# A change to a kernel

A Trainium2 kernel in raw Bass. Each change is traced through the code before it is run; then its result is given, and at the end why.

## The inputs

From the reference program:

~~~python
D_MODEL = 1024
BATCH = 1
SEQ = 1024
DEPTH = 1
GRID_W = 64
CTX_LEN = 256
N_MOD = 6
DIFF_HEADS = 4
DIFF_DH = 64
DIFF_VD = 2 * DIFF_DH
ATTN_WIDTH = DIFF_HEADS * DIFF_VD
HY_WIDTH = D_MODEL - ATTN_WIDTH
HY_ORDER = 2
HY_DIRS = 2
HY_EMB_DIM = 33
HY_BANDS = (HY_EMB_DIM - 1) // 2
HY_FILTER_ORDER = 64
HY_DECAY_TARGET = 1e-2
HY_FAST_DECAY_PCT = 0.3
HY_SLOW_DECAY_PCT = 1.5
Q_COLS = DIFF_HEADS * 2 * DIFF_DH
K_COLS = Q_COLS
V_COLS = ATTN_WIDTH
HY_COLS = (HY_ORDER + 1) * HY_WIDTH
IN_COLS = Q_COLS + K_COLS + V_COLS + HY_COLS
MIX_WIDTH = ATTN_WIDTH + HY_WIDTH
D_FF = 2816
SHORT_CONV = 3
ROPE_BASE = 10000.0
QBLOCK = 128
EPS = 1e-6
F32 = jnp.float32
CHUNK = 64
LEFT_CHUNKS = 8
HEAD_DIM = 64
N_HEADS_A = 8
N_HEADS_B = 8
WIDTH_A = N_HEADS_A * HEAD_DIM
WIDTH_B = N_HEADS_B * HEAD_DIM
MAX_REL = 128
N_REL = 2 * MAX_REL + 1
QUERY_BLOCK = 128
CONV_WIDTH = 3
IN_WIDTH = 3 * WIDTH_A + 3 * WIDTH_B + 2 * D_MODEL
_drawn_inputs = setup_inputs
def setup_inputs(seed=0):
    out = dict(first_inputs(seed))
    for name, value in second_inputs(seed + 1).items():
        if name != "x":
            out[name + "_2"] = value
    return out
def setup_inputs(seed=0):
    import zlib
    import numpy as np
    out = dict(_drawn_inputs(seed))
    spreads = {}
    factors = {'b_mod': 3.11,
     'norm_mix': 8.0,
     'norm_ffn': 8.0,
     'lam_q1': 8.0,
     'lam_k1': 8.0,
     'lam_q2': 5.138,
     'lam_k2': 22.221,
     'subln': 8.0,
     'hy_conv_b': 5.324,
     'hy_freq': 8.0,
     'hy_norm': 8.0,
     'ffn_conv_b': 8.0,
     'norm1_g_2': 5.795,
     'q_norm_g_2': 8.0,
     'k_norm_g_2': 8.0,
     'rel_bias_2': 6.343,
     'norm2_g_2': 3.804,
     'ffn_conv_b_2': 7.855}
    for name, (base, spread) in spreads.items():
        noise = np.random.default_rng([zlib.crc32(name.encode()), seed]).standard_normal(out[name].shape)
        drawn = base * np.exp(spread * noise) if base else spread * noise
        out[name] = __import__('jax').numpy.asarray(drawn.astype(out[name].dtype))
    for name, factor in factors.items():
        out[name] = (out[name] * factor).astype(out[name].dtype)
    return out
~~~

## The kernel

This version passes the check below. Parts that the changes do not touch are left out, as marked.

~~~python
from contextlib import ExitStack
import math
import numpy as np
import concourse.bass as bass
from concourse import mybir
F32 = mybir.dt.float32
F32R = mybir.dt.float32r
ALU = mybir.AluOpType
ACT = mybir.ActivationFunctionType
AX = mybir.AxisListType
S, D, C = 1024, 1024, 256
DFF = 2816
NF = DFF // 128
# ... lines 14 to 17 left out
LAM_INIT = 0.8 - 0.6 * math.exp(0.0)
SMALL = [("c", 8), ("c_ctx", 8), ("b_mod", 48), ("norm_mix", 8), ("norm_ffn", 8), ("subln", 1),
         ("hy_conv_w", 36), ("hy_conv_b", 12), ("hy_norm", 4), ("hy_skip", 8),
         ("ffn_conv_w", 3 * NF), ("ffn_conv_b", NF), ("final_norm", 8), ("norm1_g_2", 8),
         ("q_norm_g_2", 1), ("k_norm_g_2", 1), ("norm2_g_2", 8), ("ffn_conv_w_2", 6 * NF),
         ("ffn_conv_b_2", 2 * NF), ("hy_b1", 1), ("hy_b2", 1), ("hy_b3", 1), ("hy_freq", 1),
         ("lam_q1", 1), ("lam_k1", 1), ("lam_q2", 1), ("lam_k2", 1)]
SOFF = {}
_o = 0
for _n, _c in SMALL:
    SOFF[_n] = _o
    _o += _c
NSMALL = _o
SETS = {"wmod": 48, "wqkv": 12, "whyp": 12, "wout": 8, "up": 2 * NF, "down": NF,
        "proj2": 40, "br": 8, "wout2": 8, "up2": 2 * NF, "down2": NF,
# ... lines 33 to 50 stand in the diff
    for i in range(12):
        out.append(("whyp", i))
        one()
    while rest:
        one()
    for _ in range(2):
        out += [("dfwd", i) for i in range(8)] + [("dinv", i) for i in range(8)]
    out += [("wout", i) for i in range(8)]
    def ffn(up, down):
        h = NF // 2
        for fh in range(2):
            for f in range(fh * h, fh * h + h):
                out.append((up, f))
                out.append((up, NF + f))
# ... lines 65 to 71 left out
def build(nc, A, OUT):
    with ExitStack() as ctx:
        _build(nc, A, OUT, ctx)
def _build(nc, A, OUT, ctx):
    def sem(name):
        return ctx.enter_context(nc.semaphore(name))
    class Queue:
# ... lines 79 to 81 left out
        def wait(self, *toks):
            for s, v in flat(toks):
                if self.seen.get(id(s), 0) < v:
                    self.seen[id(s)] = v
                    self.e.wait_ge(s, v)
        def __call__(self, f, *toks, sig=True):
            self.wait(*toks)
            ins = f(self.e)
            self.k = self.k + 1
            if sig:
# ... lines 92 to 94 left out
        def here(self):
            return (self.sem, self.n)
# ... lines 97 to 106 left out
    pool, sp = Queue("pool", nc.gpsimd), Queue("sp", nc.sync)
    dma_n = {}
    dma_s = {}
    def dma(eng, key, dst, src, *toks):
        if key not in dma_s:
            dma_s[key], dma_n[key] = sem("d_" + key), 0
        if dma_n[key]:
            eng.wait((dma_s[key], dma_n[key]))
        eng.wait(*toks)
        dma_n[key] += 16
        eng.e.dma_start(dst, src).then_inc(dma_s[key], 16)
        return (dma_s[key], dma_n[key])
    def fence():
        PH.append((pe.k,act.k,dve.k))
        toks = [q.here() for q in (pe, act, dve, pool) if q.n] + [(dma_s[k], dma_n[k]) for k in dma_s if not k.startswith("raw")]
        for q in (act, dve, pool):
            q.wait(*toks)
    def sbx(stack, name, shape, dt=F32):
        return stack.enter_context(nc.sbuf_tensor(name, shape, dt))
    H = sbx(ctx, "H", [128, 2, 8, 1024], F32R)
    HL = sbx(ctx, "HL", [128, NH, 2, 1024], F32R)
    RAW = sbx(ctx, "RAW", [128, NR, 1024])
    small = sbx(ctx, "small", [128, NSMALL])
    ident = sbx(ctx, "ident", [128, 128])
    ones = sbx(ctx, "ones", [128, 128])
    modx = sbx(ctx, "modx", [128, 48])
    modc = sbx(ctx, "modc", [128, 16])
    gsc = sbx(ctx, "gsc", [128, 40])
    lamb = sbx(ctx, "lamb", [128, 8])
    PS = ctx.enter_context(nc.psum_tensor("PS", [128, 8, 512], F32))
    def scr(name, shape):
        return nc.dram_tensor(name, shape, F32, kind="Internal").ap()
    d_K = scr("scr_K", [16, 128, 1024])
    d_q = scr("scr_q", [4, 128, 1024])
    d_k = scr("scr_k", [4, 128, 1280])
    d_v = scr("scr_v", [10, 128, 512])
# ... lines 143 to 147 left out
    def sm(name, i=0, p=128):
        return small[0:p, SOFF[name] + i:SOFF[name] + i + 1]
    t_small = [dma(sp, "c0", small[:, :], A["small"][:, :]), dma(sp, "c1", ident[:, :], A["ident"][:, :])]
    t_ones = dve(lambda e: e.memset(ones[:, :], 1.0))
    sched = schedule()
    class Stream:
# ... lines 154 to 160 left out
        def pump(self):
            while self.nd < len(sched) and (self.nd < NR or self.raw_free[self.nd - NR] is not None):
                j = self.nd
                name, k = sched[j]
                src = A["w_" + name][k]
                self.load[j] = dma(sp, f"raw{j % NR}", RAW[:, j % NR, :], src, self.raw_free[j - NR] if j >= NR else None)
                self.nd += 1
            while self.ns < len(sched) and self.ns <= self.i + LA and self.ns < self.nd:
                j = self.ns
                if sched[j][0] == "wmod":
                    self.ns += 1
                    continue
                m = self.nsplit
                if m >= NH and (m - NH >= len(self.hl_free)):
                    break
                w = self.hl_free[m - NH] if m >= NH else None
                r, h = RAW[:, j % NR, :], HL[:, m % NH]
                t1 = act(lambda e, r=r, h=h: e.activation(h[:, 0, :], r, ACT.Copy), self.load[j], w)
                t2 = dve(lambda e, r=r, h=h: e.tensor_tensor(h[:, 1, :], r, h[:, 0, :].bitcast(F32), ALU.subtract),
                         self.load[j], w, t1)
                self.split[j] = [t1, t2]
                self.hl_slot[j] = m % NH
                self.raw_free[j] = [t1, t2]
                self.nsplit += 1
                self.ns += 1
                while self.nd < len(sched) and (self.nd < NR or self.raw_free[self.nd - NR] is not None):
                    q = self.nd
                    name, k = sched[q]
                    self.load[q] = dma(sp, f"raw{q % NR}", RAW[:, q % NR, :], A["w_" + name][k],
                                       self.raw_free[q - NR] if q >= NR else None)
                    self.nd += 1
        def take(self, name, k):
            assert sched[self.i] == (name, k), (sched[self.i], name, k)
            self.pump()
            j = self.i
            if name == "wmod":
                assert j in self.load
                return RAW[:, j % NR, :], self.load[j]
            return HL[:, self.hl_slot[j]], self.split[j]
        def done(self, tok):
            j = self.i
            if sched[j][0] == "wmod":
                self.raw_free[j] = [tok]
            else:
                self.hl_free.append([tok])
            self.i += 1
            self.pump()
    W = Stream()
    def mm(out, l, r, start, stop, toks=(), sig=False, grp=False):
        pe.k += (l.dtype == F32)
        return pe(lambda e: e.matmul(out, l, r, start=start, stop=stop, skip_group_check=grp), toks, sig=sig)
    def tr(out, x, toks=(), sig=False):
        return pe(lambda e: e.transpose(out, x, ident[:, :]), toks, sig=sig)
    bank = [None] * 8
    def mm3(out, lh, ll, rh, rl, first, last, toks=(), sig=False):
        mm(out, lh, rh, first, False, toks)
        mm(out, lh, rl, False, False)
        return mm(out, ll, rh, False, last, sig=sig)
    pair = [0]
    npair = [4]
    def next_pair():
        p = pair[0] % npair[0]
        pair[0] += 1
        return 2 * p
    def gemm_unit(unit, utok, rhs_h, rhs_l, rtok, nk=8, halves=2, width=512, koff=0):
        b = next_pair()
        for h in range(halves):
            o = PS[:, b + h, 0:width]
            for k in range(nk):
                w = slice((koff + k) * 128, (koff + k + 1) * 128)
                t = mm3(o, unit[:, 0, w], unit[:, 1, w], rhs_h(k, h), rhs_l(k, h), k == 0, k == nk - 1,
                        [utok, rtok[k], bank[b + h]], sig=(k == nk - 1))
        return b, t
    def Hh(k, h):
        return H[:, 0, k, h * 512:(h + 1) * 512]
    def Hl(k, h):
        return H[:, 1, k, h * 512:(h + 1) * 512]
    def two(b):
        return PS[:, b:b + 2, :].rearrange("p a n -> p (a n)")
    def split_to(hi, lo, src, toks, free=None):
# ... lines 241 to 330 stand in the diff
    cc = small[:, SOFF["c"]:SOFF["c"] + 16]
    t1 = act(lambda e: e.activation(sg[:, :], cc, ACT.Silu), t_small)
    tcs = [dve(lambda e, i=i: e.tensor_copy(csl[:, :, i], sg[:, 8 * i:8 * i + 8]), t1) for i in range(2)]
    tl = [dve(lambda e, i=i: e.tensor_tensor(lt[:, i:i + 1], sm(f"lam_q{i + 1}", 0, 64), sm(f"lam_k{i + 1}", 0, 64), ALU.mult), t_small) for i in range(2)]
    t = mm(PS[:, 6, 0:2], ones[0:64, :], lt[:, :], True, True, [tl, t_ones, bank[6]], sig=True)
    t = act(lambda e: e.activation(lamb[:, 0:2], PS[:, 6, 0:2], ACT.Exp), t)
    bank[6] = t
    t = dve(lambda e: e.tensor_tensor(lamb[:, 2:3], lamb[:, 1:2], lamb[:, 0:1], ALU.subtract), t)
    t_lam = dve(lambda e: e.tensor_scalar(lamb[:, 3:4], lamb[:, 2:3], LAM_INIT, None, ALU.subtract), t)
    t_sub = dve(lambda e: e.tensor_scalar(lamb[:, 4:5], sm("subln"), 1.0 - LAM_INIT, None, ALU.mult), t_small)
    def mod_unit(j):
        u, ut = W.take("wmod", j)
        for k in range(8):
            t = mm(PS[:, 7, 2 * j:2 * j + 2], u[:, k * 128:(k + 1) * 128], csl[:, k, :], k == 0, k == 7,
# ... lines 345 to 361 stand in the diff
            w = min(512, width - h)
            t = mm(PS[:, b + h // 512, 0:w], ones[:, :], acc[:, h:h + w], True, True, [toks, t_ones, bank[b + h // 512]], sig=True)
        src = two(b)[:, 0:width]
        t = dve(lambda e: e.tensor_scalar(R[:, 0:width], src, scale, EPS, ALU.mult, ALU.add), t)
# ... lines 366 to 371 stand in the diff
    v_ = sbx(heads, "v1", [128, 2, 10, 128])
    free_head = [None, None]
    tld = {}
    def load_head(h, *toks):
        s = h % 2
        w = [free_head[s], toks]
        tld[h] = [dma(pool, f"hq{s}", q_[0:64, s, 0, :], d_q[h][0:64], w), dma(pool, f"hr{s}", q_[64:128, s, 1, :], d_q[h][64:128], w),
                  dma(pool, f"hk{s}", k_[:, s, :], d_k[h], w),
                  dma(pool, f"hv{s}", v_[:, s], d_v[:, :, h * 128:(h + 1) * 128].rearrange("t p n -> p t n"), w), t_qz]
    with ExitStack() as g:
# ... lines 382 to 423 stand in the diff
            i = evn[0] % 6
            evn[0] += 1
            return i
        rest = list(range(16, 48))
        def one_mod():
            if rest:
                return mod_unit(rest.pop(0))
        def values(hsrc_h, hsrc_l, htok, ntile, name, first, dst, more):
            for u_ in range(4):
                u, ut = W.take(name, first + u_)
                for i in range(ntile):
                    for k in range(2):
                        kt = 2 * u_ + k
                        w = slice(k * 512, (k + 1) * 512)
                        t = mm3(PS[:, i, :], hsrc_h(kt, i), hsrc_l(kt, i), u[:, 0, w], u[:, 1, w], kt == 0, kt == 7,
                                [ut, htok[kt], bank[i]], sig=(k == 1))
                W.done(t)
                if more:
                    more()
            for i in range(ntile):
                s = evs()
                if i % 2:
                    te = act(lambda e, s=s, i=i: e.activation(ev[:, s, 0:512], PS[:, i, :], ACT.Copy), t, evf[s])
                else:
# ... lines 448 to 455 stand in the diff
            if upto > a:
                t = dve(lambda e, a=a: e.tensor_tensor(modx[:, a:upto], mv[:, 0, a:upto], small[:, b0 + a:b0 + upto], ALU.add), pe.here())
# ... lines 458 to 467 stand in the diff
            bank[b] = bank[b + 1] = traw
            def later():
                tt = None
                tp = pool(lambda e: e.tensor_tensor(ev[:, s2, :], ev[:, s, :], rope[:, 0, :], ALU.mult), traw, evf[s2], trp)
                for h in range(2):
                    sl = slice(h * 512, (h + 1) * 512)
                    t = mm(PS[:, 6, :], perm[:, :], ev[:, s, sl], True, True, [traw, trp, bank[6]], sig=True)
                    tt = dve(lambda e, sl=sl: e.tensor_tensor(ev[:, s, sl], PS[:, 6, :], rope[:, 1, sl], ALU.mult), t, tp, trp)
                    bank[6] = tt
                tt = dve(lambda e: e.tensor_tensor(ev[:, s, :], ev[:, s, :], ev[:, s2, :], ALU.add), tt, tp)
                evf[s2] = tt
                evf[s] = dma(pool, f"ev{s}", dst, ev[:, s, :], tt)
            return later
        later = None
        for n in range(8):
            u, ut = W.take("wqkv", n)
            b, tg = gemm_unit(u, ut, Hh, Hl, t_Hx)
            if n >= 4:
                bc = next_pair()
                for k in range(8):
                    w = slice(k * 128, (k + 1) * 128)
                    tgc = mm3(PS[:, bc, 0:256], u[:, 0, w], u[:, 1, w], Hc[:, 0, k, :], Hc[:, 1, k, :], k == 0, k == 7,
                              [t_Hc[k], bank[bc]], sig=(k == 7))
                W.done(tgc)
            else:
                W.done(tg)
# ... lines 494 to 496 left out
            if n >= 4:
                s = evs()
                te = dve(lambda e, s=s, bc=bc: e.tensor_copy(ev[:, s, 0:256], PS[:, bc, 0:256]), tgc, evf[s])
                bank[bc] = bank[bc + 1] = te
                evf[s] = dma(pool, f"ev{s}", d_k[n - 4][:, 0:256], ev[:, s, 0:256], te)
            one_mod()
        later()
        stored = [(dma_s[k], dma_n[k]) for k in dma_s if k[:2] == "ev"]
        load_head(0, stored)
        load_head(1, stored)
        cb, cw = SOFF["hy_conv_b"], SOFF["hy_conv_w"]
        for n in range(12):
            u, ut = W.take("whyp", n)
            b, tg = gemm_unit(u, ut, Hh, Hl, t_Hx)
            W.done(tg)
            s = evs()
            p = two(b)
            o = ev[:, s, :]
            w = [small[:, cw + 12 * i + n:cw + 12 * i + n + 1] for i in range(3)]
            t = act(lambda e, o=o, p=p, w=w, n=n: e.activation(o, p, ACT.Identity, bias=small[:, cb + n:cb + n + 1], scale=w[1]), tg, evf[s])
# ... lines 517 to 519 left out
            evf[s] = dma(pool, f"ev{s}", d_hy[n], o, t)
            one_mod()
        while rest:
            one_mod()
        t = flush_mod(48)
        nf = SOFF["norm_ffn"]
        t_mod2 = dve(lambda e: e.scalar_tensor_tensor(gsc[:, 16:24], modx[:, 32:40], 1.0, small[:, nf:nf + 8], ALU.add, ALU.mult), t)
        npair[0] = 4
        fence()
    ring = [0]
    def next_of(first):
        b = first + ring[0] % 2
        ring[0] += 1
# ... lines 533 to 541 stand in the diff
        t_E, t_Wt, tr_Wt = [[None, None], [None, None]], [None, None], [None, None]
        t_max = [None, None]
        t_exp = [[None, None], [None, None]]
        CH = [(0, 512), (512, 1024), (1024, 1280)]
        def scores(j, m):
            h, t = jobs[j]
            s, sj = h % 2, j % 2
            for c, (a, b) in enumerate(CH):
                tm = mm(PS[:, 3 * m + c, 0:b - a], q_[:, s, m, t * 128:(t + 1) * 128], k_[:, s, a:b], True, True,
                        [tld[h], bank[3 * m + c]], sig=(c == 2))
            pp = PS[:, 3 * m:3 * m + 3, :].rearrange("p a n -> p (a n)")[:, 0:1280]
            x = dve(lambda e: e.tensor_reduce(st[:, sj, m:m + 1], pp, AX.X, ALU.max), tm)
            t_max[m] = dve(lambda e: e.tensor_scalar(st[:, sj, 2 + m:3 + m], st[:, sj, m:m + 1], -0.125, None, ALU.mult), x)
        def exponents(j, m):
            sj = j % 2
            pp = PS[:, 3 * m:3 * m + 3, :].rearrange("p a n -> p (a n)")[:, 0:1280]
            x = act(lambda e: e.activation(E[:, sj, m, :], pp, ACT.Exp, bias=st[:, sj, 2 + m:3 + m], scale=0.125,
# ... lines 559 to 562 left out
        def combine(j):
            sj = j % 2
            x = dve(lambda e: e.reciprocal(st[:, sj, 6:8], st[:, sj, 4:6]), t_exp[sj])
            x1 = dve(lambda e: e.tensor_tensor(st[:, sj, 8:9], st[:, sj, 7:8], lamb[:, 3:4], ALU.mult), x, t_lam)
            x2 = dve(lambda e: e.tensor_scalar(Wt[:, sj, :], E[:, sj, 0, :], st[:, sj, 6:7], None, ALU.mult), x, tr_Wt[sj])
            x3 = dve(lambda e: e.scalar_tensor_tensor(Wt[:, sj, :], E[:, sj, 1, :], st[:, sj, 8:9], Wt[:, sj, :], ALU.mult, ALU.add), x1, x2)
            t_E[sj] = [x2, x3]
            t_Wt[sj] = x3
        t_WT, t_pv = [], [None]
        def turn(j, c):
# ... lines 573 to 576 left out
            for q in range(nb):
                kb = 4 * c + q
                tm = tr(PS[:, b, q * 128:(q + 1) * 128], Wt[:, sj, kb * 128:(kb + 1) * 128], [t_Wt[sj], bank[b]], sig=(q == nb - 1))
            dst = WT[:, 4 * c:4 * c + nb, i * 128:(i + 1) * 128]
            src = PS[:, b, 0:nb * 128].rearrange("p (k n) -> p k n", k=nb)
            x = act(lambda e: e.activation(dst, src, ACT.Copy), tm, t_pv[0])
            bank[b] = x
            t_WT.append(x)
            tr_Wt[sj] = tm
        t_ao = []
        done = {}
        def values_of(j):
# ... lines 589 to 591 left out
            for kb in range(10):
                tm = mm(PS[:, b, :], v_[:, s, kb, :], WT[:, kb, :], kb == 0, kb == 9, [t_WT, bank[b]], sig=(kb == 9))
# ... lines 594 to 596 left out
            x = dve(lambda e: e.tensor_copy(O[:, o, :], PS[:, b, :]), tm, done.get(j - 8))
            bank[b] = x
            y = act(lambda e: e.activation(sq[:, o, :], O[:, o, :], ACT.Square), x)
            done[j] = y
            if t == 7:
                free_head[s] = tm
                if h + 2 < 4:
                    load_head(h + 2)
        def norm_of(j):
# ... lines 606 to 608 left out
            x = mm(PS[:, b, :], ones[:, :], sq[:, o, :], True, True, [done[j], bank[b]], sig=True)
# ... lines 610 to 613 left out
            x = dve(lambda e: e.scalar_tensor_tensor(O[:, o, :], O[:, o, :], lamb[:, 4:5], sq[:, o, :], ALU.mult, ALU.mult), x, t_sub)
            sl = slice((t // 4) * 512, (t // 4 + 1) * 512)
            r = split_to(H[:, 0, h, sl], H[:, 1, h, sl], O[:, o, :], x)
            done[j] = r
            t_ao.append(r)
# ... lines 619 to 621 left out
        for j in range(35):
# ... lines 623 to 627 left out
                values_of(j - 2)
            if 0 < j < 33:
                turn(j - 1, 0)
            if j + 1 < 32:
                exponents(j + 1, 0)
                scores(j + 1, 1)
            if 0 < j < 33:
                turn(j - 1, 1)
                turn(j - 1, 2)
            if j + 1 < 32:
                exponents(j + 1, 1)
            if j % 4 == 2 and j > 4:
# ... lines 640 to 645 stand in the diff
        kt_ = sbx(g, "kt", [128, 2, 1024])
        tp_ = sbx(g, "tp", [128, 2, 1024])
        t_z = [dma(sp, f"z{c}", z[:, c, :], d_hy[c], act.here(), dve.here(), pool.here(), pe.here(), t_ao, [(dma_s[k], dma_n[k]) for k in ("ev0", "ev1", "ev2", "ev3", "ev4", "ev5")]) for c in range(4)]
        tpf, ktf = [None, None], [None, None]
        t_PM = None
        for o in range(2):
            for c in range(4):
                s = c % 2
                x1 = dve(lambda e, s=s, c=c: e.tensor_tensor(tp_[:, s, 0:512], z[:, c, 0:512], z[:, c, 1023:511:-1], ALU.add), t_z[c], tpf[s])
                x2 = dve(lambda e, s=s, c=c: e.tensor_tensor(tp_[:, s, 512:1024], z[:, c, 0:512], z[:, c, 1023:511:-1], ALU.subtract), t_z[c], tpf[s])
                for b in range(8):
                    tm = tr(PS[:, b, c * 128:(c + 1) * 128], tp_[:, s, b * 128:(b + 1) * 128], [x1, x2, bank[b]], sig=(b == 7))
                tpf[s] = tm
            t_P = []
            for st_ in range(4):
                for pm in range(2):
                    b = 4 * pm + st_
                    sl = slice(pm * 512, (pm + 1) * 512)
                    t1 = act(lambda e, b=b, sl=sl, st_=st_: e.activation(H[:, 0, 4 + st_, sl], PS[:, b, :], ACT.Copy), tm, t_PM)
                    t2 = dve(lambda e, b=b, sl=sl, st_=st_: e.tensor_tensor(H[:, 1, 4 + st_, sl], PS[:, b, :], H[:, 0, 4 + st_, sl].bitcast(F32), ALU.subtract), t1, t_PM)
                    bank[b] = t2
                    t_P.append([t1, t2])
            t_QR = []
            for ft in range(8):
                s = ft % 2
                tk = dma(pool, f"kt{s}", kt_[:, s, :], d_K[8 * o + ft], ktf[s])
                u, ut = W.take("dfwd", ft)
                b = 2 * (ft % 2)
                for pm in range(2):
                    for k in range(4):
                        w = slice(pm * 512 + k * 128, pm * 512 + (k + 1) * 128)
                        sl = slice(pm * 512, (pm + 1) * 512)
                        t = mm3(PS[:, b + pm, :], u[:, 0, w], u[:, 1, w], H[:, 0, 4 + k, sl], H[:, 1, 4 + k, sl], k == 0, k == 3,
                                [ut, t_P, bank[b + pm]], sig=(k == 3))
                W.done(t)
                U, V = PS[:, b, :], PS[:, b + 1, :]
                Kr, Ki = kt_[:, s, 0:512], kt_[:, s, 512:1024]
                a, c_ = tp_[:, s, 0:512], tp_[:, s, 512:1024]
                x1 = dve(lambda e, a=a, U=U, Kr=Kr: e.tensor_tensor(a, U, Kr, ALU.mult), t, tk, tpf[s])
                x2 = dve(lambda e, c_=c_, V=V, Kr=Kr: e.tensor_tensor(c_, V, Kr, ALU.mult), t, tk, tpf[s])
                x3 = dve(lambda e, Kr=Kr, V=V, Ki=Ki: e.tensor_tensor(Kr, V, Ki, ALU.mult), x1, x2)
# ... lines 687 to 694 left out
            for ft in range(8):
                u, ut = W.take("dinv", ft)
# ... lines 697 to 706 left out
            for c in range(4):
                s = c % 2
                tk = dma(pool, f"kt{s}", kt_[:, s, :], d_hy[4 + 4 * o + c], ktf[s])
# ... lines 710 to 712 left out
                x1 = dve(lambda e, z1=z1, a=a, sk=sk: e.scalar_tensor_tensor(z1, z1, sk, a, ALU.mult, ALU.add), t_z[c])
                x2 = dve(lambda e, z2=z2, a=a, sk=sk: e.scalar_tensor_tensor(z2, z2, sk, a, ALU.mult, ALU.add), t_z[c])
# ... lines 715 to 720 left out
        ta = None
        for c in range(4):
            if c == 0:
                ta = act(lambda e: e.activation(tp_[:, 0, :], z[:, 0, :], ACT.Square), t_z[0], tpf)
            else:
                t = act(lambda e, c=c: e.activation(tp_[:, 1, :], z[:, c, :], ACT.Square), t_z[c], tpf, ta)
                ta = dve(lambda e: e.tensor_tensor(tp_[:, 0, :], tp_[:, 0, :], tp_[:, 1, :], ALU.add), t, ta)
        tr_ = stat(kt_[:, 0, :], 0, tp_[:, 0, :], [ta, ktf], 4, 1024, 1.0 / 512)
        t_hy = []
        for c in range(4):
            gn = sm("hy_norm", c)
            x = dve(lambda e, c=c, gn=gn: e.scalar_tensor_tensor(z[:, c, :], z[:, c, :], gn, kt_[:, 0, :], ALU.mult, ALU.mult), tr_)
            t_hy.append(split_to(H[:, 0, 4 + c, :], H[:, 1, 4 + c, :], z[:, c, :], x, t_PM))
        t_H = [t_ao[2 * i:2 * i + 2] for i in range(4)] + t_hy
        fence()
    def out_proj(g, X, acc, tmp, xsrc, gate, units, t_H, key):
        ta = None
        tx = []
        fr = [None, None]
        fq = [None, None]
        t_in = {}
        for n in range(8):
            s = n % 2
            t_in[n] = dma(pool, f"{key}{s}", tmp[:, s, :], xsrc[n], fr[s])
            u, ut = W.take(units, n)
# ... lines 746 to 753 left out
            if n == 0:
                ta = act(lambda e: e.activation(acc[:, :], X[:, 0, :], ACT.Square), x)
            else:
                y = act(lambda e, n=n, s=s: e.activation(tmp[:, s, :], X[:, n, :], ACT.Square), x)
                ta = dve(lambda e, s=s: e.tensor_tensor(acc[:, :], acc[:, :], tmp[:, s, :], ALU.add), y, ta)
# ... lines 759 to 761 left out
    def to_H(X, R, tr_, tmp, gcol, shcol, hfree, toks=None):
        out = []
        fr = [None, None]
# ... lines 765 to 786 left out
        ta = None
        tx = []
# ... lines 789 to 870 left out
        X = sbx(g, "X1", [128, 8, 1024])
        acc = sbx(g, "acc1", [128, 1024])
# ... lines 873 to 903 left out
    q_ = sbx(heads, "q2", [128, 2, 2, 1024])
    k_ = sbx(heads, "k2", [128, 2, 1024])
# ... lines 906 to 917 left out
        ev = sbx(g, "ev2", [128, 6, 1024])
# ... lines 919 to 929 left out
        npair[0] = 3
# ... lines 931 to 996 left out
        npair[0] = 4
        fence()
    with ExitStack() as g:
        B = sbx(g, "B2", [128, 8, 640])
        NS = 5
        E = sbx(g, "E2", [128, NS, 1025])
        Sc = B[:, :, :].rearrange("p h n -> p (h n)").rearrange("p (s n) -> p s n", s=NS)
        bias_read = [None]
        WT = sbx(g, "WT2", [128, 8, 512])
# ... lines 1006 to 1010 left out
        t_H = [[], []]
# ... lines 1012 to 1156 left out
        hfree = pe.here()
        t_H = [split_to(H[:, 0, i, :], H[:, 1, i, :], mixed[:, i, :], tmx[i], hfree) for i in range(8)]
        fence()
    with ExitStack() as g:
        X = sbx(g, "X2", [128, 8, 1024])
        acc = sbx(g, "acc2", [128, 1024])
# ... lines 1163 to 1169 left out
        with ExitStack() as g2:
            tx, _ = ffn(g2, X, t_H, "up2", "down2", True, None, acc, True)
            sp.wait(tx)
# ... lines 1173 to 1175 left out
    K = {}
# ... lines 1177 to 1182 left out
    tok = np.arange(1024)
# ... lines 1184 to 1206 left out
    dl = np.abs(np.linspace(mn, mx, 2048, dtype=f32))
# ... lines 1208 to 1212 left out
    fr = np.arange(512)
# ... lines 1214 to 1227 left out
    for ft in range(8):
# ... lines 1229 to 1284 left out
    A, feed = {}, {}
    for n, a in arrays.items():
        A[n] = nc.dram_tensor(f"in_{n}", a.shape, mybir.dt.from_np(a.dtype), kind="ExternalInput").ap()
# ... lines 1288 to 1294 left out
~~~

## The check

Each version is built for the chip and then run in the instruction-level simulator with its race detector on. The run must end, and the outputs must be finite and agree with the reference within bounds. A version can fail by a data race, a semaphore race, a deadlock, NaN or inf, wrong values, a read of memory that it has not written, or a refusal by the build. The simulator fills memory that was never written with NaN and refuses most reads of bytes that still belong to an earlier tile.

## Change 1, to the kernel above

~~~diff
--- before.py
+++ after.py
@@ -33,18 +33,23 @@
         "fcos": 4, "fsin": 4, "dfwd": 8, "dinv": 8}
 def schedule():
     out = []
+    first = [("wmod", j) for j in range(16)]
+    out += first[:4]
+    first = first[4:]
     for _ in range(2):
-        out += [("fcos", i) for i in range(4)] + [("fsin", i) for i in range(4)]
-    out += [("wmod", j) for j in range(16)]
+        for f in [("fcos", i) for i in range(4)] + [("fsin", i) for i in range(4)]:
+            out.append(f)
+            if first:
+                out.append(first.pop(0))
     rest = [("wmod", j) for j in range(16, 48)]
     def one():
         if rest:
             out.append(rest.pop(0))
     for i in range(8, 12):
         out.append(("wqkv", i))
-        one()
     for i in range(8, 12):
         out.append(("wqkv", i))
+        one()
     for i in range(8):
         out.append(("wqkv", i))
         one()
@@ -241,90 +246,6 @@
         t1 = act(lambda e: e.activation(hi, src, ACT.Copy), toks, free)
         t2 = dve(lambda e: e.tensor_tensor(lo, src, hi.bitcast(F32), ALU.subtract), toks, free, t1)
         return [t1, t2]
-    with ExitStack() as g:
-        w4 = sbx(g, "w4", [64, 2048])
-        dl = sbx(g, "dl", [128, 2048])
-        zf = sbx(g, "zf", [33, 1024])
-        w1 = sbx(g, "w1", [33, 64])
-        w23 = sbx(g, "w23", [64, 128])
-        fcol = sbx(g, "fcol", [128, 16])
-        ha = [sbx(g, f"ha{i}", [64, 1024]) for i in range(4)]
-        win = sbx(g, "win", [128, 2, 1024])
-        hw = sbx(g, "hw", [128, 2, 1024])
-        eo = sbx(g, "eo", [128, 2, 1024])
-        ks = sbx(g, "ks", [128, 2, 512])
-        ko = sbx(g, "ko", [128, 4, 1024])
-        tc = [dma(sp, "c2", w4[:, :], A["hy_w4"][:, :]), dma(sp, "c3", dl[:, :], A["deltas"][:, :]),
-              dma(sp, "c4", zf[:, :], A["zf"][:, :]), dma(sp, "c5", w1[:, :], A["hy_w1"][:, :]),
-              dma(sp, "c6", w23[:, 0:64], A["hy_w2"][:, :]), dma(sp, "c7", w23[:, 64:128], A["hy_w3"][:, :]),
-              dma(sp, "c8", fcol[:, :], A["fcol"][:, :])]
-        MAG = 12582912.0
-        C1, C2 = 6.28125, 2 * math.pi - 6.28125
-        PIF = 3.1415925
-        cur, ct = zf, tc
-        for layer in range(3):
-            lhs = (w1[:, :], w23[:, 0:64], w23[:, 64:128])[layer]
-            K = 33 if layer == 0 else 64
-            for h in range(2):
-                tm = mm(PS[0:64, h, :], lhs, cur[0:K, h * 512:(h + 1) * 512], True, True, [ct, tc, bank[h]], sig=True)
-            pp = PS[0:64, 0:2, :].rearrange("p a n -> p (a n)")
-            a0, a1, a2 = ha[0], ha[1], ha[2 + layer % 2]
-            t = dve(lambda e, pp=pp, layer=layer: e.tensor_scalar(a0[:, :], pp, sm(f"hy_b{layer + 1}", 0, 64), sm("hy_freq", 0, 64), ALU.add, ALU.mult), tm, t_small)
-            bank[0] = bank[1] = t
-            t = dve(lambda e: e.tensor_scalar(a1[:, :], a0[:, :], 1.0 / (2 * math.pi), MAG, ALU.mult, ALU.add), t)
-            t = dve(lambda e: e.tensor_scalar(a1[:, :], a1[:, :], MAG, None, ALU.subtract), t)
-            t = dve(lambda e: e.scalar_tensor_tensor(a0[:, :], a1[:, :], -C1, a0[:, :], ALU.mult, ALU.add), t)
-            t = dve(lambda e: e.scalar_tensor_tensor(a0[:, :], a1[:, :], -C2, a0[:, :], ALU.mult, ALU.add), t)
-            t = dve(lambda e: e.tensor_scalar(a0[:, :], a0[:, :], PIF, -PIF, ALU.min, ALU.max), t)
-            ct = act(lambda e, a2=a2: e.activation(a2[:, :], a0[:, :], ACT.Sin), t)
-            cur = a2
-        h3, t_h3 = cur, ct
-        t_win, t_eo, t_hw = [None] * 2, [None] * 2, [None] * 2
-        t_ko = [None] * 4
-        t_used = None
-        for o in range(2):
-            t_H = []
-            for mt in range(8):
-                b = 4 + 2 * (mt % 2)
-                s = mt % 2
-                tw = act(lambda e, s=s, o=o, mt=mt: e.activation(win[:, s, :], dl[:, o * 1024:(o + 1) * 1024], ACT.Exp,
-                                                                scale=fcol[:, mt:mt + 1]), tc, t_hw[s])
-                for c in range(2):
-                    tm = mm(PS[:, b + c, :], h3[:, mt * 128:(mt + 1) * 128], w4[:, (2 * o + c) * 512:(2 * o + c + 1) * 512],
-                            True, True, [t_h3, tc, bank[b + c]], sig=True)
-                th = dve(lambda e, b=b, s=s: e.tensor_tensor(hw[:, s, :], two(b), win[:, s, :], ALU.mult), tm, tw, t_eo[s])
-                bank[b] = bank[b + 1] = th
-                t_hw[s] = th
-                te = dve(lambda e, s=s, mt=mt: e.scalar_tensor_tensor(eo[:, s, 0:512], hw[:, s, 512:1024], fcol[:, 8 + mt:9 + mt],
-                                                                    hw[:, s, 0:512], ALU.mult, ALU.add), th, t_H[mt - 2] if mt >= 2 else None, t_used)
-                tp = pool(lambda e, s=s: e.tensor_tensor(eo[:, s, 512:1024], hw[:, s, 0:512], hw[:, s, 512:1024], ALU.subtract),
-                          th, t_H[mt - 2] if mt >= 2 else None, t_used)
-                t_eo[s] = [te, tp]
-                t_H.append(split_to(H[:, 0, mt, :], H[:, 1, mt, :], eo[:, s, :], [te, tp], t_used))
-            for part in range(2):
-                for ft in range(4):
-                    u, ut = W.take(("fcos", "fsin")[part], ft)
-                    b = 2 * (ft % 2)
-                    off = part * 512
-                    for par in range(2):
-                        for k in range(4):
-                            kk = 4 * par + k
-                            w = slice(kk * 128, (kk + 1) * 128)
-                            t = mm3(PS[:, b + par, :], u[:, 0, w], u[:, 1, w], H[:, 0, kk, off:off + 512], H[:, 1, kk, off:off + 512],
-                                    k == 0, k == 3, [ut, t_H[kk], bank[b + par]], sig=(k == 3))
-                    W.done(t)
-                    s = ft % 2
-                    ti = ft % 2 * 2
-                    tk = act(lambda e, s=s, b=b: e.activation(ks[:, s, :], PS[:, b + 1, :], ACT.Copy), t)
-                    bank[b + 1] = tk
-                    x1 = dve(lambda e, s=s, b=b, ti=ti: e.tensor_tensor(ko[:, ti, 0:512], PS[:, b, :], ks[:, s, :], ALU.add), t, tk, t_ko[ti])
-                    x2 = dve(lambda e, s=s, b=b, ti=ti: e.tensor_tensor(ko[:, ti + 1, 0:512], PS[:, b, :], ks[:, s, :], ALU.subtract), t, tk, t_ko[ti + 1])
-                    bank[b] = x2
-                    act.wait(x2)
-                    t_ko[ti] = dma(pool, f"ko{ti}", d_K[8 * o + ft][:, off:off + 512], ko[:, ti, 0:512], x1)
-                    t_ko[ti + 1] = dma(pool, f"ko{ti + 1}", d_K[8 * o + 4 + ft][:, off:off + 512], ko[:, ti + 1, 0:512], x2)
-            t_used = pe.here()
-        fence()
     csl = sbx(ctx, "csl", [128, 8, 2])
     sg = sbx(ctx, "sgc", [128, 16])
     lt = sbx(ctx, "lt", [64, 2])
@@ -345,17 +266,6 @@
                    [ut, tcs, bank[7]], sig=(k == 7))
         W.done(t)
         return t
-    for j in range(16):
-        t = mod_unit(j)
-    b0 = SOFF["b_mod"]
-    mv = PS[:, 7, 0:96].rearrange("p (j c) -> p c j", c=2)
-    tx = dve(lambda e: e.tensor_tensor(modx[:, 0:16], mv[:, 0, 0:16], small[:, b0:b0 + 16], ALU.add), t, t_small)
-    tc_ = dve(lambda e: e.tensor_tensor(modc[:, 0:16], mv[:, 1, 0:16], small[:, b0:b0 + 16], ALU.add), t, t_small)
-    n0 = SOFF["norm_mix"]
-    nm = small[:, n0:n0 + 8]
-    t_gx = dve(lambda e: e.scalar_tensor_tensor(gsc[:, 0:8], modx[:, 8:16], 1.0, nm, ALU.add, ALU.mult), tx)
-    t_gc = dve(lambda e: e.scalar_tensor_tensor(gsc[:, 8:16], modc[:, 8:16], 1.0, nm, ALU.add, ALU.mult), tc_)
-    t_mod = [t_gx, t_gc, tx, tc_]
     def stat(R, b, acc, toks, n, width=1024, scale=1.0 / 1024):
         t = None
         for h in range(0, width, 512):
@@ -366,6 +276,142 @@
         bank[b] = bank[b + 1] = t
         t = act(lambda e: e.activation(R[:, 0:width], R[:, 0:width], ACT.Sqrt), t)
         return dve(lambda e: e.reciprocal(R[:, 0:width], R[:, 0:width]), t)
+    xs_ = ctx.enter_context(ExitStack())
+    X = sbx(xs_, "Xp", [128, 8, 1024])
+    Rx = sbx(xs_, "Rx", [128, 1024])
+    Rc = sbx(xs_, "Rc", [128, 256])
+    npair[0] = 3
+    with ExitStack() as g:
+        w4 = sbx(g, "w4", [64, 2048])
+        dl = sbx(g, "dl", [128, 2048])
+        zf = sbx(g, "zf", [33, 1024])
+        w1 = sbx(g, "w1", [33, 64])
+        w23 = sbx(g, "w23", [64, 128])
+        fcol = sbx(g, "fcol", [128, 16])
+        h3 = sbx(g, "h3", [64, 1024])
+        win = sbx(g, "win", [128, 2, 1024])
+        hw = sbx(g, "hw", [128, 2, 1024])
+        eo = sbx(g, "eo", [128, 2, 1024])
+        ks = sbx(g, "ks", [128, 2, 512])
+        ko = sbx(g, "ko", [128, 4, 512])
+        ha = [win[0:64, 0], win[0:64, 1], h3, hw[0:64, 0]]
+        xc = ko[:, :, :].rearrange("p a n -> p (a n)").rearrange("p (k n) -> p k n", k=8)
+        tc = [dma(sp, "c2", w4[:, :], A["hy_w4"][:, :]), dma(sp, "c3", dl[:, :], A["deltas"][:, :]),
+              dma(sp, "c4", zf[:, :], A["zf"][:, :]), dma(sp, "c5", w1[:, :], A["hy_w1"][:, :]),
+              dma(sp, "c6", w23[:, 0:64], A["hy_w2"][:, :]), dma(sp, "c7", w23[:, 64:128], A["hy_w3"][:, :]),
+              dma(sp, "c8", fcol[:, :], A["fcol"][:, :])]
+        W.pump()
+        txc = dma(sp, "xc", xc, A["ctxT"].rearrange("k p n -> p k n"))
+        txl = [dma(sp, f"x{i}", X[:, i, :], A["xT"][i]) for i in range(8)]
+        for j in range(2):
+            mod_unit(j)
+        sums = {}
+        def squares(i0, i1):
+            for i in range(i0, i1):
+                if i < 4:
+                    add_square(xc[:, 2 * i, :], Rc[:, :], 256, i, txc)
+                    add_square(xc[:, 2 * i + 1, :], Rc[:, :], 256, i + 1, txc)
+                add_square(X[:, i, :], Rx[:, :], 1024, i, txl[i])
+        nsq = [0]
+        sq_free = [None, None]
+        def add_square(x, acc, w, i, tok):
+            if i == 0:
+                sums[w] = act(lambda e: e.activation(acc, x, ACT.Square), tok)
+                return
+            q = nsq[0] % 2
+            nsq[0] += 1
+            o = eo[:, q, 0:w]
+            t = act(lambda e: e.activation(o, x, ACT.Square), tok, sq_free[q])
+            sums[w] = sq_free[q] = pool(lambda e: e.tensor_tensor(acc, acc, o, ALU.add), t, sums[w])
+        MAG = 12582912.0
+        C1, C2 = 6.28125, 2 * math.pi - 6.28125
+        PIF = 3.1415925
+        cur, ct = zf, tc
+        for layer in range(3):
+            lhs = (w1[:, :], w23[:, 0:64], w23[:, 64:128])[layer]
+            K = 33 if layer == 0 else 64
+            b = next_pair()
+            for h in range(2):
+                tm = mm(PS[0:64, b + h, :], lhs, cur[0:K, h * 512:(h + 1) * 512], True, True, [ct, tc, bank[b + h]], sig=True)
+            pp = PS[0:64, b:b + 2, :].rearrange("p a n -> p (a n)")
+            a0, a1, a2 = ha[0], ha[1], ha[2 + layer % 2]
+            if layer:
+                mod_unit(1 + layer)
+            t = dve(lambda e, pp=pp, layer=layer: e.tensor_scalar(a0[:, :], pp, sm(f"hy_b{layer + 1}", 0, 64), sm("hy_freq", 0, 64), ALU.add, ALU.mult), tm, t_small)
+            bank[b] = bank[b + 1] = t
+            t = dve(lambda e: e.tensor_scalar(a1[:, :], a0[:, :], 1.0 / (2 * math.pi), MAG, ALU.mult, ALU.add), t)
+            t = dve(lambda e: e.tensor_scalar(a1[:, :], a1[:, :], MAG, None, ALU.subtract), t)
+            t = dve(lambda e: e.scalar_tensor_tensor(a0[:, :], a1[:, :], -C1, a0[:, :], ALU.mult, ALU.add), t)
+            t = dve(lambda e: e.scalar_tensor_tensor(a0[:, :], a1[:, :], -C2, a0[:, :], ALU.mult, ALU.add), t)
+            t = dve(lambda e: e.tensor_scalar(a0[:, :], a0[:, :], PIF, -PIF, ALU.min, ALU.max), t)
+            squares((0, 2, 5)[layer], (2, 5, 8)[layer])
+            ct = act(lambda e, a2=a2: e.activation(a2[:, :], a0[:, :], ACT.Sin), t)
+            cur = a2
+        t_h3 = ct
+        t_sq = [sums[1024], sums[256]]
+        t_eo, t_hw = [None] * 2, [t_h3] * 2
+        t_ko = [t_sq] * 4
+        t_used = t_sq
+        nf_ = 4
+        for o in range(2):
+            t_H = []
+            for mt in range(8):
+                b = next_pair()
+                s = mt % 2
+                tw = act(lambda e, s=s, o=o, mt=mt: e.activation(win[:, s, :], dl[:, o * 1024:(o + 1) * 1024], ACT.Exp,
+                                                                scale=fcol[:, mt:mt + 1]), tc, t_hw[s])
+                for c in range(2):
+                    tm = mm(PS[:, b + c, :], h3[:, mt * 128:(mt + 1) * 128], w4[:, (2 * o + c) * 512:(2 * o + c + 1) * 512],
+                            True, True, [t_h3, tc, bank[b + c]], sig=True)
+                th = dve(lambda e, b=b, s=s: e.tensor_tensor(hw[:, s, :], two(b), win[:, s, :], ALU.mult), tm, tw, t_eo[s])
+                bank[b] = bank[b + 1] = th
+                t_hw[s] = th
+                te = dve(lambda e, s=s, mt=mt: e.scalar_tensor_tensor(eo[:, s, 0:512], hw[:, s, 512:1024], fcol[:, 8 + mt:9 + mt],
+                                                                    hw[:, s, 0:512], ALU.mult, ALU.add), th, t_H[mt - 2] if mt >= 2 else None, t_used)
+                tp = pool(lambda e, s=s: e.tensor_tensor(eo[:, s, 512:1024], hw[:, s, 0:512], hw[:, s, 512:1024], ALU.subtract),
+                          th, t_H[mt - 2] if mt >= 2 else None, t_used)
+                t_eo[s] = [te, tp]
+                t_H.append(split_to(H[:, 0, mt, :], H[:, 1, mt, :], eo[:, s, :], [te, tp], t_used))
+            if o == 0:
+                t_rx = stat(Rx, next_pair(), Rx, sums[1024], 8)
+                t_rc = stat(Rc, next_pair(), Rc, sums[256], 8, 256)
+            for part in range(2):
+                for ft in range(4):
+                    u, ut = W.take(("fcos", "fsin")[part], ft)
+                    b = next_pair()
+                    off = part * 512
+                    for par in range(2):
+                        for k in range(4):
+                            kk = 4 * par + k
+                            w = slice(kk * 128, (kk + 1) * 128)
+                            t = mm3(PS[:, b + par, :], u[:, 0, w], u[:, 1, w], H[:, 0, kk, off:off + 512], H[:, 1, kk, off:off + 512],
+                                    k == 0, k == 3, [ut, t_H[kk], bank[b + par]], sig=(k == 3))
+                    W.done(t)
+                    if nf_ < 16:
+                        t_last = mod_unit(nf_)
+                        nf_ += 1
+                    s = ft % 2
+                    ti = ft % 2 * 2
+                    tk = act(lambda e, s=s, b=b: e.activation(ks[:, s, :], PS[:, b + 1, :], ACT.Copy), t)
+                    bank[b + 1] = tk
+                    x1 = dve(lambda e, s=s, b=b, ti=ti: e.tensor_tensor(ko[:, ti, 0:512], PS[:, b, :], ks[:, s, :], ALU.add), t, tk, t_ko[ti])
+                    x2 = dve(lambda e, s=s, b=b, ti=ti: e.tensor_tensor(ko[:, ti + 1, 0:512], PS[:, b, :], ks[:, s, :], ALU.subtract), t, tk, t_ko[ti + 1])
+                    bank[b] = x2
+                    act.wait(x2)
+                    t_ko[ti] = dma(pool, f"ko{ti}", d_K[8 * o + ft][:, off:off + 512], ko[:, ti, 0:512], x1)
+                    t_ko[ti + 1] = dma(pool, f"ko{ti + 1}", d_K[8 * o + 4 + ft][:, off:off + 512], ko[:, ti + 1, 0:512], x2)
+            t_used = pe.here()
+        fence()
+    t = t_last
+    b0 = SOFF["b_mod"]
+    mv = PS[:, 7, 0:96].rearrange("p (j c) -> p c j", c=2)
+    tx = dve(lambda e: e.tensor_tensor(modx[:, 0:16], mv[:, 0, 0:16], small[:, b0:b0 + 16], ALU.add), t, t_small)
+    tc_ = dve(lambda e: e.tensor_tensor(modc[:, 0:16], mv[:, 1, 0:16], small[:, b0:b0 + 16], ALU.add), t, t_small)
+    n0 = SOFF["norm_mix"]
+    nm = small[:, n0:n0 + 8]
+    t_gx = dve(lambda e: e.scalar_tensor_tensor(gsc[:, 0:8], modx[:, 8:16], 1.0, nm, ALU.add, ALU.mult), tx)
+    t_gc = dve(lambda e: e.scalar_tensor_tensor(gsc[:, 8:16], modc[:, 8:16], 1.0, nm, ALU.add, ALU.mult), tc_)
+    t_mod = [t_gx, t_gc, tx, tc_]
     heads = ctx.enter_context(ExitStack())
     q_ = sbx(heads, "q1", [128, 2, 2, 1024])
     k_ = sbx(heads, "k1", [128, 2, 1280])
@@ -382,42 +428,26 @@
         Hc = sbx(g, "Hc", [128, 2, 8, 256], F32R)
         rope = sbx(g, "rope", [128, 2, 1024])
         perm = sbx(g, "perm", [128, 128])
-        gn = g.enter_context(ExitStack())
-        X = sbx(gn, "Xp", [128, 8, 1024])
-        xc = sbx(gn, "xc", [128, 8, 256])
-        ev, acc, R = q_[:, 0], q_[:, 1, 0, :], q_[:, 1, 1, :]
-        txl = [dma(sp, f"x{i}", X[:, i, :], A["xT"][i], act.here(), dve.here(), pool.here(), pe.here(), t_ko) for i in range(8)]
-        txc = dma(sp, "xc", xc[:, :, :], A["ctxT"].rearrange("k p n -> p k n"))
+        xc = k_[:, :, :].rearrange("p a n -> p (a n)")[:, 0:2048].rearrange("p (k n) -> p k n", k=8)
+        txc = dma(sp, "xc", xc, A["ctxT"].rearrange("k p n -> p k n"), act.here(), dve.here(), pool.here(), pe.here(), t_ko)
         trp = [dma(sp, "c9", rope[:, :, :], A["rope"][:, :, :]), dma(sp, "c10", perm[:, :], A["perm"][:, :])]
-        def norm_in(src, toks, n, width, gcol, shcol, Hd, hfree):
-            ta = None
-            fr = [None] * 2
+        def norm_in(src, toks, R, width, gcol, shcol, Hd, hfree):
             xs, gs, sh = ([f(i) for i in range(8)] for f in (src, gcol, shcol))
-            for i in range(8):
-                s, x = ev[:, i % 2, 0:width], xs[i]
-                if i == 0:
-                    ta = act(lambda e: e.activation(acc[:, 0:width], x, ACT.Square), toks[i], dve.here(), pe.here())
-                else:
-                    t = act(lambda e: e.activation(s, x, ACT.Square), toks[i], fr[i % 2])
-                    ta = dve(lambda e: e.tensor_tensor(acc[:, 0:width], acc[:, 0:width], s, ALU.add), t, ta)
-                    fr[i % 2] = ta
-            tr_ = stat(R, 4, acc, ta, n, width)
             out = []
             for i in range(8):
                 x, g_, h_, hi, lo = xs[i], gs[i], sh[i], Hd(0, i), Hd(1, i)
-                t = dve(lambda e: e.scalar_tensor_tensor(x, x, g_, R[:, 0:width], ALU.mult, ALU.mult), tr_, t_mod)
+                t = dve(lambda e: e.scalar_tensor_tensor(x, x, g_, R[:, 0:width], ALU.mult, ALU.mult), toks[i], t_rx, t_rc, t_mod)
                 t1 = act(lambda e: e.activation(hi, x, ACT.Identity, bias=h_), t, hfree)
                 t2 = dve(lambda e: e.scalar_tensor_tensor(lo, x, h_, hi.bitcast(F32), ALU.add, ALU.subtract), t1, hfree)
                 out.append([t1, t2])
             return out
-        t_Hc = norm_in(lambda i: xc[:, i, :], [txc] * 8, 8, 256, lambda i: gsc[:, 8 + i:9 + i], lambda i: modc[:, i:i + 1],
+        t_Hx = norm_in(lambda i: X[:, i, :], txl, Rx, 1024, lambda i: gsc[:, i:i + 1], lambda i: modx[:, i:i + 1],
+                       lambda h, i: H[:, h, i, :], None)
+        t_Hc = norm_in(lambda i: xc[:, i, :], [txc] * 8, Rc, 256, lambda i: gsc[:, 8 + i:9 + i], lambda i: modc[:, i:i + 1],
                        lambda h, i: Hc[:, h, i, :], None)
-        t_Hx = norm_in(lambda i: X[:, i, :], txl, 8, 1024, lambda i: gsc[:, i:i + 1], lambda i: modx[:, i:i + 1],
-                       lambda h, i: H[:, h, i, :], None)
         fence()
-        gn.close()
         t_qz = [dve(lambda e: e.memset(q_[64:128, :, 0, :], 0.0)), dve(lambda e: e.memset(q_[0:64, :, 1, :], 0.0))]
-        ev = sbx(g, "evp", [128, 6, 1024])
+        ev = X[:, 0:6]
         evf = [None] * 6
         evn = [0]
         def evs():
@@ -448,8 +478,6 @@
                     te = dve(lambda e, s=s, i=i: e.tensor_copy(ev[:, s, 0:512], PS[:, i, :]), t, evf[s])
                 bank[i] = te
                 evf[s] = dma(pool, f"ev{s}", dst(i), ev[:, s, 0:512], te)
-        values(lambda k, i: Hc[:, 0, k, i * 128:(i + 1) * 128], lambda k, i: Hc[:, 1, k, i * 128:(i + 1) * 128],
-               t_Hc, 2, "wqkv", 8, lambda i: d_v[i], one_mod)
         mods_done = [16]
         def flush_mod(upto):
             a = mods_done[0]
@@ -458,10 +486,10 @@
                 mods_done[0] = upto
                 bank[7] = t
                 return t
-        flush_mod(20)
         values(lambda k, i: H[:, 0, k, i * 128:(i + 1) * 128], lambda k, i: H[:, 1, k, i * 128:(i + 1) * 128],
                t_Hx, 8, "wqkv", 8, lambda i: d_v[2 + i], None)
-        npair[0] = 3
+        values(lambda k, i: Hc[:, 0, k, i * 128:(i + 1) * 128], lambda k, i: Hc[:, 1, k, i * 128:(i + 1) * 128],
+               t_Hc, 2, "wqkv", 8, lambda i: d_v[i], one_mod)
         def rope_job(b, tg, dst):
             s, s2 = evs(), evs()
             traw = act(lambda e: e.activation(ev[:, s, :], two(b), ACT.Copy), tg, evf[s])
@@ -533,9 +561,10 @@
         return b
     with ExitStack() as g:
         E = sbx(g, "E1", [128, 2, 2, 1280])
-        Wt = sbx(g, "Wt1", [128, 2, 1280])
-        WT = sbx(g, "WT1", [128, 10, 512])
-        O = sbx(g, "O1", [128, 2, 512])
+        xf = X[:, :, :].rearrange("p k n -> p (k n)")
+        WT = xf[:, 0:5120].rearrange("p (k n) -> p k n", k=10)
+        Wt = xf[:, 5120:7680].rearrange("p (s n) -> p s n", s=2)
+        O = Rx[:, :].rearrange("p (s n) -> p s n", s=2)
         sq = sbx(g, "sq1", [128, 2, 512])
         st = sbx(g, "st1", [128, 2, 12])
         jobs = [(h, t) for h in range(4) for t in range(8)]
@@ -640,6 +669,7 @@
                 norm_of(j - 3)
         fence()
     heads.close()
+    xs_.close()
     with ExitStack() as g:
         QR = sbx(g, "QR", [128, 2, 8, 1024], F32R)
         z = sbx(g, "z", [128, 4, 1024])
~~~

### Trace

1. The diff in order:
 - `schedule()` puts wmod 0–3 first, then one wmod after each of the first 12 fcos/fsin units. The `one()` calls move to the second wqkv 8–11 pass.
 - The filter block moves below `stat`, and `X`, `Rx`, `Rc` are allocated in `xs_`. `npair[0] = 3` comes early, `ha` aliases `win`/`h3`/`hw`, and `xc` aliases `ko`. Sums of squares run on ACT and Pool through `eo`, and `stat` runs in place.
 - `norm_in` loses its statistics, and `xc` is reloaded into `k_`.
 - `ev` becomes `X[:, 0:6]`. The two `values` calls swap and `flush_mod(20)` goes.
 - Attention takes `WT`, `Wt`, `O` from `X` and `Rx`. `xs_.close()` follows `heads.close()`.

2. Does the unit order still match `take`'s assert? The code takes wmod 0, 1 before the layers, then `mod_unit(1 + layer)` gives 2 and 3. Next come f0, wmod 4, f1, wmod 5, and so on to f11, wmod 15, then f12–f15. `nf_` runs 4 to 15, twelve units. The schedule pops twelve after f0–f11. Later, wqkv 8–11 go without `one`, then with it, matching `more=None` followed by `one_mod`. The orders agree.

3. Can the stream stall? For unit j, all units below j are done, so `raw_free[j - NR]` exists. An HL slot for split m needs m−NH < the number of finished split units, which holds for the current unit. Every printed wait names an instruction already emitted, so no cycle arises. The sp waits for the second `xc` also name only earlier work.

4. Squares counting. `squares` ranges are 0–2, 2–5, 5–8, so X tiles 0..7 each come once. For xc, i=0 passes tiles 0, 1 with indices 0, 1; i=1 passes tiles 2, 3 with indices 1, 2; i=3 passes 6, 7 with 3, 4. Only the first call has index 0 and initializes `Rc`; all eight tiles are summed. `Rx` is initialized likewise at i=0.

5. Are the squares ordered? ACT writes `eo[:, q, 0:w]` after `sq_free[q]`, and Pool adds after `t, sums[w]`. The Trainium skill's GPSIMD page says consecutive Pool instructions do not form a barrier between cores. Here each accumulation waits for its predecessor's completion. Later `eo` writes wait for `t_used = t_sq`, the last Pool tokens, and `ko` writes wait for `t_ko = [t_sq] * 4`. This covers the ACT reads of `xc` in `ko`, including tile 0 through the first Rc addition.

6. The `ha` aliases. Layers 0, 1, 2 write `h3`, `hw[0:64,0]`, `h3`. Layer 1 reads h3 and layer 2 reads hw; the layer 2 write of h3 comes after its own matmul through `tm`. Rewriting `a0` after Sin has read it is ordered by matmul waiting `ct`, then DVE waiting `tm`. `win` is overwritten by Exp after `t_hw = [t_h3] * 2`. `hw` is overwritten after `tm`, whose matmul waited `t_h3`. The final result lies in h3, as the later reads expect.

7. `stat` in place: could `Rx` be overwritten while PE reads it? The DVE write waits for `t`, the second half's matmul. The Trainium skill's TensorE page states that matmuls complete in program order, so the first half is finished too. Rc at width 256 makes one matmul. The banks come from `next_pair()` and carry `bank[b]` waits.

8. PSUM during the filter. Pairs use banks 0–5, lambda bank 6, mods bank 7 columns 0–31. Each mod group ends before the next starts, so clearing the written bits harms no partial sum. The bank 7 reads `tx`, `tc_` wait for `t_last`, mod 15.

9. The swapped `values`. Hx tile 7 now writes bank 7 with `bank[7]` still None. Is the read by `tx`/`tc_` over? The matmul waits `htok[kt]`; t_Hx entries descend from a DVE operation waiting `t_mod`, which holds `tx` and `tc_`. So it is. After eviction, `bank[7] = te`, and mod 16 waits for it. Mods 16–19 now follow the overwrite and survive in columns 32–39. `mods_done` is 16, so the first later flush starts there; removing `flush_mod(20)` loses nothing, since no 8-tile write to bank 7 follows mod 16 in printed code.

10. The second `xc` in `k_`: 2048 of 2560 words fit. Its DMA waits for ACT, DVE, Pool, PE and `t_ko`, so any reused filter bytes are idle; rope and perm follow on the same waited queue. `norm_in` scales X and xc after `toks[i], t_rx, t_rc, t_mod`. `load_head` overwrites `k_` from Pool after `fence()`. The zero halves of `q_` are set after the fence, and `q_` no longer serves as scratch.

11. `ev = X[:, 0:6]`: ACT, DVE and Pool write it after the fence that covers the norm's reads. Six slots of 1024 fit eight tiles. Its store DMAs have keys `ev…`, so the fence before attention waits for them.

12. Attention aliases: WT is words 0–5119 (10×512), Wt 5120–7679 (2×1280), O 1024 words in Rx. They are disjoint, and written by ACT or DVE behind the fence. `z` DMAs after the close wait on all engines and the ev stores; QR and kt users are fenced.

13. Space per partition, where it can be compared. The filter phase now takes 37 + about 61 = about 98 KiB. The projection phase is 37+36+24.5 = 97.5 KiB against 100.5 KiB before (36+24.5+40). Attention is 37+36+20+4 = 97 KiB. The old peak of 100.5 KiB is not exceeded.

14. Operand legality. Pool additions touch only SBUF. The new views start at partition 0, so two-input DVE operations stay in one quadrant. `ha` entries and `xc` are plain row views inside one partition.

15. Nothing found fails. The riskiest new access is the write of bank 7 by the Hx values while `bank[7]` is None, closed by `htok[kt]` through `t_mod`. The squares held in `eo` and the `xc` held in `ko` are next, closed by `t_sq`. What remains open is only in left-out lines. The forecast is a pass.

Verdict before the run: it passes the check (chance of passing: 86 in 100).

### Result

The version passed the check.

## Why change 1 passed

A near version failed with a data race:

~~~text
RaceCondition: Single-core race (core 0)
WRITE(win) without proper synchronization with prior op READ(win) which is Activation instruction #23, but this WRITE is only synchronized with Activation instructions through #20.
Prior Instruction I-285 : ACT Activation wait:S[s_dve]>=28 out=[dt.float32@h3_set:[[1024, 64], [1, 1024]]] in=[dt.float32@win_set:[[2048, 64], [1, 1024]], 0, 1, 0] func=ActivationFunctionType.Sin  update:S[s_act]++1
Current Instruction I-293 : ACT Activation wait:S[d_c8]>=16 out=[dt.float32@win_set:[[2048, 128], [1, 1024]]] in=[dt.float32@dl_set:[[2048, 128], [1, 1024]], 0, dt.float32@fcol_set:[[16, 128], [1, 1]], 0] func=ActivationFunctionType.Exp  update:S[s_act]++1
~~~

From that version to this one:

~~~diff
--- before.py
+++ after.py
@@ -309,7 +309,7 @@
         def squares(i0, i1):
             for i in range(i0, i1):
-                tiles = [(xc[:, j, :], Rc[:, :], 256, j) for j in range(2 * i, 2 * i + 2)] if i < 4 else []
-                for x, acc, w, j in [] if i >= 4 else tiles:
-                    add_square(x, acc, w, j, txc)
+                if i < 4:
+                    add_square(xc[:, 2 * i, :], Rc[:, :], 256, i, txc)
+                    add_square(xc[:, 2 * i + 1, :], Rc[:, :], 256, i + 1, txc)
                 add_square(X[:, i, :], Rx[:, :], 1024, i, txl[i])
         nsq = [0]
@@ -350,6 +350,6 @@
         t_h3 = ct
         t_sq = [sums[1024], sums[256]]
-        t_win, t_eo, t_hw = [None] * 2, [None] * 2, [None] * 2
-        t_ko = [None] * 4
+        t_eo, t_hw = [None] * 2, [t_h3] * 2
+        t_ko = [t_sq] * 4
         t_used = t_sq
         nf_ = 4
~~~

The place most easily broken is the new alias `ha = [win[0:64, 0], win[0:64, 1], h3, hw[0:64, 0]]`. The last layer's Sin reads `a0`, which is now `win` slot 0, and the first Exp of the `mt` loop overwrites that slot. The Exp's other token, `tc`, covers only input loads. What orders it after the Sin is `t_eo, t_hw = [None] * 2, [t_h3] * 2`, because the Exp takes `t_hw[s]` and `t_h3` is that Sin's token.

The near version had `t_hw` as `[None] * 2`. Its message names this pair: I-285, the Sin from `win` to `h3`, and I-293, the Exp into `win`, waiting only on `S[d_c8]>=16`. It adds that ACT was synchronized only through #20, while the Sin is #23. The original kernel kept `ha` in buffers of its own, so no such pair existed.

The deciding rule: an ACT write after an ACT read of the same bytes needs a completion wait or an explicit drain. The Trainium skill calls ScalarE's queue strict FIFO, but the checker does not accept queue order here. Whether the near version would harm a chip is not run.

The same edit adds `t_ko = [t_sq] * 4` for the first `ko` writes; `t_used = t_sq`, which the near version had too, already orders them after the squares' reads of `xc`, and no message shows a fault there. Swapping the `tiles` loop for direct calls leaves every tile summed once.

The trace in hindsight. Step 6 decided it: "`win` is overwritten by Exp after `t_hw = [t_h3] * 2`" is exactly the wait the near version lacked. Step 15 ranked bank 7 as riskiest and left the `win` alias out, though its closure through `t_mod` is sound.

Recounted: twelve interleaved wmod units, 4 to 15; mods 16–19 in columns 32–39; `Wt` in words 5120–7679; 97.5 KiB against 100.5 KiB in the projection phase.

Step 3 leans on left-out parts of `Stream` and the values of `NR` and `NH`; the run settles that the stream does not stall in the simulator.

To carry over. When scratch tiles are folded into buffers of a later loop, check that each buffer's first write in that loop carries a token for the last read under the old name, or follows a fence or an earlier wait that covers that read, even when both run on one engine, since initial `None` tokens drop that wait.
